# A change to a kernel

A Trainium2 kernel in raw Bass. Each change is traced through the code before it is run; then its result is given, and at the end why.

## The inputs

From the reference program:

~~~python
D_MODEL = 1024
BATCH = 1
SEQ = 512
DEPTH = 2
CTX_LEN = 256
GRID_W = 64
W_BRANCH = 512
N_BRANCH = 3
N_HEADS = 8
N_KV_HEADS = 2
GROUP = N_HEADS // N_KV_HEADS
HEAD_DIM = 64
ROPE_FREQS = HEAD_DIM // 4
ROPE_BASE = 10000.0
Q_BLOCK = 128
ATTN_SCALE = HEAD_DIM ** -0.5
HYENA_ORDER = 2
FILTER_EMB = 33
FILTER_BANDS = (FILTER_EMB - 1) // 2
FILTER_HIDDEN = 64
HYENA_TARGET = 1e-2
FAST_DECAY_PCT = 0.3
SLOW_DECAY_PCT = 1.5
MIN_DECAY = math.log(HYENA_TARGET) / SLOW_DECAY_PCT
MAX_DECAY = math.log(HYENA_TARGET) / FAST_DECAY_PCT
EPS = 1e-6
A_COLS = 4 * W_BRANCH
H_COLS = 4 * W_BRANCH
Q_COLS = N_HEADS * HEAD_DIM
KV_COLS = N_KV_HEADS * HEAD_DIM
H_OFF = A_COLS
C_OFF = H_OFF + H_COLS
K_OFF = C_OFF + Q_COLS
V_OFF = K_OFF + KV_COLS
Z_OFF = V_OFF + KV_COLS
G_OFF = Z_OFF + W_BRANCH
IN_COLS = G_OFF + N_BRANCH * D_MODEL
kernel_name = 'hybrid_conv_hyena_gqa_dit_block'
_drawn_inputs = setup_inputs
def setup_inputs(seed: int = 0) -> dict:
    key = jax.random.key(seed)
    ks = jax.random.split(key, 22)
    f32 = jnp.float32
    nrm = lambda k, shape, s: jax.random.normal(k, shape, f32) * s
    return {
        'x': nrm(ks[0], (BATCH, SEQ, D_MODEL), 1.0),
        'c': nrm(ks[1], (BATCH, D_MODEL), 1.0),
        'ctx': nrm(ks[2], (BATCH, CTX_LEN, D_MODEL), 1.0),
        'c_ctx': nrm(ks[3], (D_MODEL,), 1.0),
        'norm_g': 1.0 + nrm(ks[4], (DEPTH, D_MODEL), 0.02),
        'w_mod': nrm(ks[5], (DEPTH, D_MODEL, 3 * D_MODEL), 0.5 * D_MODEL ** -0.5),
        'b_mod': nrm(ks[6], (DEPTH, 3 * D_MODEL), 0.02),
        'w_in': nrm(ks[7], (DEPTH, D_MODEL, IN_COLS), D_MODEL ** -0.5),
        'conv_a': nrm(ks[8], (DEPTH, 3, W_BRANCH), 3 ** -0.5),
        'conv_h': nrm(ks[9], (DEPTH, 3, 3 * W_BRANCH), 3 ** -0.5),
        'filt_w1': nrm(ks[10], (DEPTH, FILTER_EMB, FILTER_HIDDEN), FILTER_EMB ** -0.5),
        'filt_b1': nrm(ks[11], (DEPTH, FILTER_HIDDEN), 0.02),
        'filt_w2': nrm(ks[12], (DEPTH, FILTER_HIDDEN, FILTER_HIDDEN), FILTER_HIDDEN ** -0.5),
        'filt_b2': nrm(ks[13], (DEPTH, FILTER_HIDDEN), 0.02),
        'filt_w3': nrm(ks[14], (DEPTH, FILTER_HIDDEN, HYENA_ORDER * 2 * W_BRANCH), FILTER_HIDDEN ** -0.5),
        'filt_b3': nrm(ks[15], (DEPTH, HYENA_ORDER * 2 * W_BRANCH), 0.02),
        'filt_freq': 1.0 + nrm(ks[16], (DEPTH, 2, FILTER_HIDDEN), 0.1),
        'hyena_bias': nrm(ks[17], (DEPTH, HYENA_ORDER, W_BRANCH), 0.5),
        'q_norm_g': 1.0 + nrm(ks[18], (DEPTH, HEAD_DIM), 0.02),
        'k_norm_g': 1.0 + nrm(ks[19], (DEPTH, HEAD_DIM), 0.02),
        'w_branch': nrm(ks[20], (DEPTH, N_BRANCH, W_BRANCH, D_MODEL), W_BRANCH ** -0.5),
        'w_out': nrm(ks[21], (DEPTH, D_MODEL, D_MODEL), D_MODEL ** -0.5),
    }
def setup_inputs(seed=0):
    import zlib
    import numpy as np
    out = dict(_drawn_inputs(seed))
    spreads = {}
    factors = {'ctx': 8.0,
     'c_ctx': 3.853,
     'norm_g': 7.014,
     'b_mod': 3.115,
     'filt_w1': 3.404,
     'filt_b1': 8.0,
     'filt_w2': 3.196,
     'filt_b2': 8.0,
     'filt_w3': 3.877,
     'filt_b3': 59.463,
     'filt_freq': 8.0,
     'q_norm_g': 64.0,
     'k_norm_g': 64.0}
    for name, (base, spread) in spreads.items():
        noise = np.random.default_rng([zlib.crc32(name.encode()), seed]).standard_normal(out[name].shape)
        drawn = base * np.exp(spread * noise) if base else spread * noise
        out[name] = __import__('jax').numpy.asarray(drawn.astype(out[name].dtype))
    for name, factor in factors.items():
        out[name] = (out[name] * factor).astype(out[name].dtype)
    return out
~~~

## The kernel

This version passes the check below. Parts that the changes do not touch are left out, as marked.

~~~python
import concourse.bass as bass
from concourse import mybir
from contextlib import ExitStack, contextmanager
D = 1024
KD = D // 128
SEQ, CTX = 512, 256
DEPTH = 2
WB = 512
CB = WB // 128
NH, NKV, HD = 8, 2, 64
FEMB, FHID = 33, 64
# ... lines 12 to 21 stand in the diff
V_NG, V_BM, V_CONV, V_HB, V_QG, V_KG, V_FIL = 0, 8, 32, 80, 88, 89, 90
NV = 94
C1, C2 = 6.28125, 0.0019350051879882812
# ... lines 25 to 27 left out
def build(nc, d_stream, d_mod, d_cc, d_x, d_ctx, d_vec, d_fw1, d_fw2, d_w3, d_feats, d_dec, d_tab, d_rope,
          d_x1, d_ctx1, d_out):
    f32, f32r = mybir.dt.float32, mybir.dt.float32r
    ACT, ALU, AX = mybir.ActivationFunctionType, mybir.AluOpType, mybir.AxisListType
    K = 1024
    BASE = 16512
    def at(name, shape, kb, dt=f32):
        return nc.alloc_sbuf_tensor_at(name, shape, dt, offset=BASE + int(kb * K))
# ... lines 36 to 52 left out
    mx = at("mx", [128, 32], 46.3125)
    knorm = at("knorm", [128, 2], 46.4375)
    nms = at("nms", [128, 2, 4], 46.5)
    nrs = at("nrs", [128, 2, 4], 46.53125)
# ... lines 57 to 65 stand in the diff
    mrow = at("mrow", [2, 6, 512], 171)
    traw = at("traw", [128, 4096], 191)
    feats = at("feats", [FEMB, SEQ], 85)
# ... lines 69 to 109 left out
    v_hi = at("v_hi", [128, 6, 128], 137, f32r)
    v_lo = at("v_lo", [128, 6, 128], 140, f32r)
    ropes = at("ropes", [128, 2, SEQ], 143)
    oT = at("oT", [128, CB, SEQ], 149)
    pt_hi = at("pt_hi", [128, 2, 6, 256], 157, f32r)
    pt_lo = at("pt_lo", [128, 2, 6, 256], 169, f32r)
    pb = at("pb", [128, 2, SEQ + CTX], 181)
    rb = at("rb", [128, 2, 256], 187)
    qraw = at("qraw", [128, 5, SEQ], 157)
# ... lines 119 to 132 stand in the diff
        def sem(name):
            return ctx.enter_context(nc.semaphore(name))
        s_raw = [sem(f"s_raw{b}") for b in range(RAW)]
# ... lines 136 to 148 left out
        class Job:
            def __init__(self, name, layer, who, full, first_unit):
# ... lines 151 to 160 left out
                steps, nt = NH * T, 6 if full else 2
                self.total = dict(xin=16 * (layer == 0 or who == 1), sq=8, msq=7, msd=1, ms=1, nmsd=1, nms=1, rt=1, rs=1, nrt=1, nrs=1, rbc=1, xt=8,  hh=8, hl=8,
                                  qraw=nt, rsx=1, qsq=nt - 1, qn=nt - 1, qbc=nt - 1)
                if full:
                    self.total.update(
                        fil=48, tab=16, dec=16, w3=32, rope=16 * (who == 0), xr=16, stored=16 * KD,
                        tabh=CB, tabl=CB, fm=2, fa=2, fs=2, eva=9 + 18, ze=2, cv=1 + 3 * CB, fva=2 * CB, fvd=2 * CB, pa=CB, ya=CB,
                        kgen=4 * T, kd=4 * T, kt=4 * T, kh=4 * T, kl=4 * T, kab=4 * T, ksum=4 * T, kn=4, kf=4 * FT, ke=4 * FT, kuse=4 * FT,
# ... lines 169 to 176 stand in the diff
                    key = self.prefix + n
                    if key not in sems:
# ... lines 179 to 181 left out
            def s(self, name):
                assert name in self.total, name
                return sems[self.prefix + name]
            def at(self, name, value):
                return self.s(name), value + self.base[name]
        u = 0
        jobs = []
        for name, layer, who, full in (("c0", 0, 1, True), ("x0", 0, 0, True), ("c1", 1, 1, False), ("x1", 1, 0, True)):
            jobs.append(Job(name, layer, who, full, u))
# ... lines 191 to 193 left out
        full_jobs = (c0, x0, x1_)
        before = {c0: None, x0: c0, c1: x0, x1_: x0}
# ... lines 196 to 201 stand in the diff
            def __call__(self, ins):
                self.n += 1
# ... lines 204 to 206 left out
            def loop(self, count, steps):
                start = self.n
                with self.eng.Fori(0, count, 1) as i:
                    self.at = i * steps
                    yield i
                    assert self.n - start == steps, (self.n - start, steps)
                self.at = 0
                self.n = start + steps * count
        def mm3(out, hi, lo, m_hi, m_lo, start, stop, shared=False):
            nc.tensor.matmul(out, hi, m_hi, start=start, stop=False, skip_group_check=shared)
            nc.tensor.matmul(out, hi, m_lo, start=False, stop=False, skip_group_check=shared)
            return nc.tensor.matmul(out, lo, m_hi, start=False, stop=stop, skip_group_check=shared)
        block = ctx.enter_context(nc.Block())
        @block.sync
        def _(sp):
            def unit(src, index, n, i=0, per=0):
                b = n % RAW
                if n >= RAW:
                    sp.wait_ge(s_lo, n - RAW + 1 + i * per)
                sp.dma_start(raw[:, b, :], src[bass.ds(index, 1)].rearrange("o p c -> p (o c)")).then_inc(s_raw[b], 16)
# ... lines 227 to 254 left out
        def _(pool):
# ... lines 256 to 267 left out
            def start(j):
                L, T, ly, prev = j.L, j.T, j.layer, before[j]
                if prev is not None:
                    pool.wait_ge(*prev.at("mg", KD))
# ... lines 272 to 275 left out
                if not j.full:
                    return
# ... lines 278 to 288 stand in the diff
            for j in full_jobs:
                L, T, ly = j.L, j.T, j.layer
                pool.wait_ge(*j.at("kgen", 2 * T))
                pool.dma_start(w3s[:, :, :], d_w3[ly, 1]).then_inc(j.s("w3"), 16)
                if j.who == 0:
                    pool.wait_ge(*j.at("fin", 4))
                    pool.dma_start(ropes[:, :, :], d_rope).then_inc(j.s("rope"), 16)
                pool.wait_ge(*j.at("oout", NH * T // 2))
# ... lines 297 to 301 left out
                dst = d_out if (ly == 1) else (d_x1, d_ctx1)[j.who]
                for d in range(KD):
                    pool.wait_ge(*j.at("xo", d + 1))
                    pool.dma_start(dst[:, d, :], xr[:, d, 0:L]).then_inc(j.s("stored"), 16)
        @block.scalar
        def _(act):
            chain = Chain(act, s_act)
            def split_hi(n, i=0, per=0):
                n += LEAD
                if n >= N_UNITS:
                    return
                act.wait_ge(s_raw[n % RAW], 16 * (n // RAW + 1) + i * (16 * per // RAW))
                if n >= RING:
                    act.wait_ge(s_used, n - RING + 1 + i * per)
                nc.scalar.activation(w_hi[:, n % RING, :], raw[:, n % RAW, :], ACT.Copy).then_inc(s_hi, 1)
            def used(n, i=0, per=0):
                act.wait_ge(s_used, n + 1 + i * per)
            def square(j, k):
                if j is x1_:
                    act.wait_ge(*x0.at("xo", k + 1))
# ... lines 322 to 325 left out
                nc.scalar.activation(sq[:, j.who, k % 2, 0:j.L], x_of(j)[:, k, 0:j.L], ACT.Square).then_inc(j.s("sq"), 1)
            def sine(j, layer):
                if layer == 1 and before[j] is not None:
                    act.wait_ge(*before[j].at("gl", KD))
                act.wait_ge(*j.at("fa", layer + 1))
                to = h1[:, 0:j.L] if layer == 0 else h2[0:FHID, 0:j.L]
                nc.scalar.activation(to, arg[:, 0:j.L], ACT.Sin).then_inc(j.s("fs"), 1)
            def root(j):
                act.wait_ge(*j.at("nms", 1))
                nc.scalar.activation(nrs[:, j.who, 0:j.T], nms[:, j.who, 0:j.T], ACT.Sqrt).then_inc(j.s("nrt"), 1)
            def modulate(j, k):
# ... lines 337 to 339 left out
                nc.scalar.activation(h_of(j)[0][:, k, 0:j.L], xt[:, j.who, k % 2, 0:j.L], ACT.Identity,
                                     bias=modv[:, j.layer, k, j.who:j.who + 1]).then_inc(j.s("hh"), 1)
# ... lines 342 to 374 left out
            for j in full_jobs:
                L, T, Lh, FT, ly, who = j.L, j.T, j.Lh, j.FT, j.layer, j.who
# ... lines 377 to 389 left out
                with act.Fori(0, 2, 1) as i:
                    for ti in range(9):
# ... lines 392 to 395 left out
                        bank = ps[:, ti % 8, 0:L]
# ... lines 397 to 399 left out
                        elif ti % 4 == 3:
                            nc.scalar.activation(szh[:, 0:L], bank, ACT.Silu).then_inc(j.s("eva"), 1)
                        else:
                            act.wait_ge(*j.at("cv", 6 * i + (3 * sub + 1)))
                            nc.scalar.activation(pads[:, 1 + ti % 4, 1:L + 1], bank, ACT.Copy).then_inc(j.s("eva"), 1)
                        if ti in (0, 4):
                            nc.scalar.activation(tab_hi[:, bass.ds(i * (2 * tw) + sub * tw, tw)], traw[:, bass.ds(i * (2 * tw) + sub * tw, tw)],
                                                 ACT.Copy).then_inc(j.s("tabh"), 1)
                if j is x1_:
                    head_roots(c1, 2 * c1.T, rsx_c)
                def gated(r, f):
# ... lines 411 to 413 left out
                    if f == 0:
                        used(n + 1)
                        if r:
                            act.wait_ge(*j.at("ya", r))
                        nc.scalar.activation(pa[:, 0:L], ps[:, 6, 0:L], ACT.Copy).then_inc(j.s("fva"), 1)
# ... lines 419 to 422 left out
                for r in range(4):
                    for tt in range(T):
                        act.wait_ge(*j.at("kt", r * T + tt + 1))
                        nc.scalar.activation(kp_hi[:, tt, :], kt[:, tt % 2, :], ACT.Copy).then_inc(j.s("kh"), 1)
# ... lines 427 to 433 left out
                    for ft in range(FT):
# ... lines 435 to 437 left out
                        nc.scalar.activation(e_sb[:, :], ps[:, 2 * ft, :], ACT.Copy).then_inc(j.s("ke"), 1)
# ... lines 439 to 444 left out
                    for ft in range(FT):
# ... lines 446 to 449 left out
                        nc.scalar.activation(e_sb[:, :], ps[:, 2 * ft, :], ACT.Copy).then_inc(j.s("ue"), 1)
# ... lines 451 to 455 left out
                        nc.scalar.activation(y_hi[:, :, :, :].rearrange("p a b c -> p (a b c)"),
                                             p1[:, :, :, :].rearrange("p a b c -> p (a b c)"), ACT.Copy).then_inc(j.s("yh"), 1)
                uq = j.u0 + U_QKV
# ... lines 459 to 464 stand in the diff
                    used(uq + U_Q + 2 * n + 1)
                    nc.scalar.activation(zs[:, n, 0:L], ps[:, (7, 2)[n], 0:L], ACT.Silu).then_inc(j.s("ze"), 1)
# ... lines 467 to 479 stand in the diff
                act.wait_ge(*j.at("vt", 1))
                nc.scalar.activation(v_hi[:, 0:j.kt, :].rearrange("p a c -> p (a c)"),
                                     ps[:, 0:2, :].rearrange("p a c -> p (a c)")[:, 0:j.nk], ACT.Copy).then_inc(j.s("vh"), 1)
                steps = NH * T
                def exps(s):
# ... lines 485 to 492 stand in the diff
                    grp, q = s // 2, s % 2
                    act.wait_ge(*j.at("tp", s + 1))
                    if grp >= 2:
                        act.wait_ge(*j.at("pv", grp - 1))
                    nc.scalar.activation(pt_hi[:, grp % 2, 0:j.kt, 128 * q:128 * q + 128],
                                         ps[:, 4:6, :].rearrange("p a c -> p (a c)")[:, 0:j.nk].rearrange("p (a c) -> p a c", c=128),
                                         ACT.Copy).then_inc(j.s("ph"), 1)
                def spread(grp):
# ... lines 501 to 508 stand in the diff
                        exps(s + 1)
# ... lines 510 to 534 stand in the diff
                    for nx in after[j]:
                        if nx is not x1_:
# ... lines 537 to 548 left out
        def _(dve):
            chain = Chain(dve, s_dve)
            V = nc.vector
            def split_lo(n, i=0, per=0):
                n += LEAD
                if n >= N_UNITS:
                    return
                dve.wait_ge(s_hi, n + 1 + i * per)
                V.tensor_tensor(w_lo[:, n % RING, :], raw[:, n % RAW, :], w_hi[:, n % RING, :].bitcast(f32), ALU.subtract)\
                 .then_inc(s_lo, 1)
            def used(n, i=0, per=0):
                dve.wait_ge(s_used, n + 1 + i * per)
# ... lines 561 to 568 left out
            def arguments(j, layer):
                L = j.L
                dve.wait_ge(*j.at("fm", layer + 1))
# ... lines 572 to 581 left out
                dve.wait_ge(*j.at("fa", layer + 1))
            def norm(j):
                T, w = j.T, j.who
                dve.wait_ge(*j.at("nmsd", 1))
                V.tensor_scalar(nms[:, w, 0:T], ps[:, (5, 7)[w], 0:T], 1.0 / D, EPS, ALU.mult, ALU.add).then_inc(j.s("nms"), 1)
                dve.wait_ge(*j.at("nms", 1))
                rsqrt(T, nrs[:, w], nms[:, w], nnu[:, w], j.at("nrt", 1), j.at("nrs", 1))
            def modulate(j, k):
                L, w, ly = j.L, j.who, j.layer
# ... lines 591 to 593 left out
                        dve.wait_ge(*j.at("xin", 16))
                if k >= 2:
# ... lines 596 to 601 stand in the diff
            def head_norms(j, n):
                dve.wait_ge(*j.at("msd", 1))
                V.tensor_scalar(ms[:, 0:n], ps[:, 5 if j is c1 else 6, 0:n], 1.0 / HD, EPS, ALU.mult, ALU.add).then_inc(j.s("ms"), 1)
                dve.wait_ge(*j.at("ms", 1))
                rsqrt(n, rs, ms, nu, j.at("rt", 1), j.at("rs", 1))
            def head_normed(j, m, rows, bank):
                dve.wait_ge(*j.at("qbc", m + 1))
                L = j.L
                dst = kx[:, SEQ:SEQ + L] if (m == 0 and j.who == 1) else qn[:, m, 0:L]
                c = V_KG if m == 0 else V_QG
                V.scalar_tensor_tensor(out=dst, in0=rows[:, m, 0:L], scalar=vec[:, j.layer, c:c + 1],
                                       in1=ps[:, bank, 0:L], op0=ALU.mult, op1=ALU.mult).then_inc(j.s("qn"), 1)
                dve.wait_ge(*j.at("qn", m + 1))
# ... lines 615 to 618 left out
            for ly in range(DEPTH):
                if ly == 1:
                    norm(c0)
                dve.wait_ge(s_mcol, ly + 1)
# ... lines 623 to 628 left out
            for j in full_jobs:
                L, T, Lh, FT, ly, who = j.L, j.T, j.Lh, j.FT, j.layer, j.who
# ... lines 631 to 640 left out
                if j.full:
# ... lines 642 to 648 left out
                    dve.sem_inc(j.s("cv"), 1)
                    def short_conv(kind, i, y, last=None):
                        w0, w1, w2 = [vec[:, ly, bass.ds(i + (V_CONV + (3 * kind + t) * CB), 1)] for t in range(3)]
                        row = pads[:, kind]
# ... lines 653 to 707 left out
                            V.tensor_tensor(y, y, pa[:, 0:L], ALU.mult).then_inc(j.s("ya"), 1)
                    dve.wait_ge(*j.at("dec", 16))
                    for r in range(4):
# ... lines 711 to 758 left out
                        for ft in range(FT):
# ... lines 760 to 771 left out
                            V.tensor_tensor(p1[:, 1, :, :], uu[:, 0, :, :], uu[:, 1, :, :], ALU.subtract).then_inc(j.s("eo"), 1)
# ... lines 773 to 781 left out
                        for ct in range(2):
# ... lines 783 to 787 left out
                            chain(V.scalar_tensor_tensor(out=z, in0=ps[:, 4 + ct, 0:L].rearrange("p (two i) -> p two i", two=2), scalar=knorm[:, ct:ct + 1],
                                                         in1=z, op0=ALU.mult, op1=ALU.add))
                            ins = V.tensor_tensor(u_row, z, by_parity(x12[:, o, c, 0:L]), ALU.mult)
# ... lines 791 to 795 left out
                dve.wait_ge(*j.at("ya", CB))
                uq = j.u0 + U_QKV
# ... lines 798 to 807 stand in the diff
                    chain(V.stream_shuffle(qsh[:, :, :], qn[:, :, :], mask))
# ... lines 809 to 815 stand in the diff
                for g in range(NKV):
                    rows = slice(64 * g, 64 * g + 64)
                    dve.wait_ge(*j.at("ksp", 2 * g + 2))
# ... lines 819 to 825 stand in the diff
                    dve.wait_ge(*j.at("ksp", 5 + e))
                    V.tensor_tensor(q_hl[other, e:NH:2, 0:L], src[rows, :, 0:L], q_hl[rows, e:NH:2, 0:L].bitcast(f32), ALU.subtract)\
                     .then_inc(j.s("ksl"), 1)
                dve.wait_ge(*j.at("vh", 1))
                V.tensor_tensor(v_lo[:, 0:j.kt, :].rearrange("p a c -> p (a c)"),
# ... lines 831 to 841 stand in the diff
                    dve.wait_ge(*j.at("ph", s + 1))
                    V.tensor_tensor(pt_lo[:, grp % 2, 0:j.kt, 128 * q:128 * q + 128],
                                    ps[:, 4:6, :].rearrange("p a c -> p (a c)")[:, 0:j.nk].rearrange("p (a c) -> p a c", c=128),
                                    pt_hi[:, grp % 2, 0:j.kt, 128 * q:128 * q + 128].bitcast(f32), ALU.subtract).then_inc(j.s("pl"), 1)
# ... lines 846 to 848 left out
                def out_of(grp):
                    h, q = grp // (T // 2), grp % (T // 2)
                    g = h // (NH // NKV)
                    rows = slice(64 * g, 64 * g + 64)
# ... lines 853 to 859 stand in the diff
                    if s + 1 < steps:
                        maxima(s + 1)
                    recip(s)
# ... lines 863 to 899 stand in the diff
                        split_lo(ug + U_G + 2 * d + half)
                    used(ug + U_G + 2 * d + 1)
                    V.scalar_tensor_tensor(out=xr[:, d, 0:L], in0=ps[:, d % 4, 0:L], scalar=modv[:, ly, 2 * KD + d, who:who + 1],
                                           in1=xr[:, d, 0:L], op0=ALU.mult, op1=ALU.add).then_inc(j.s("xo"), 1)
                    for nx in after[j]:
                        if nx.full and d == 1:
                            dve.wait_ge(*j.at("gl", KD))
# ... lines 907 to 913 left out
        def _(pe):
# ... lines 915 to 917 left out
            def unit(n, out, m_hi, m_lo, first, last, i=0, per=0):
                w_ready(n, i, per)
                for k in range(4):
                    hi = w_hi[:, n % RING, 128 * k:128 * k + 128]
                    lo = w_lo[:, n % RING, 128 * k:128 * k + 128]
                    ins = mm3(out, hi, lo, m_hi(k), m_lo(k), first and k == 0, last and k == 3)
                ins.then_inc(s_used, 1)
            def tile(n, out, a_hi, a_lo, i=0, per=0):
                for half in range(2):
                    unit(n + half, out, lambda k: a_hi(4 * half + k), lambda k: a_lo(4 * half + k), half == 0, half == 1, i, per)
# ... lines 928 to 961 left out
            for n in range(DEPTH * KD):
                ly, k = n // KD, n % KD
# ... lines 964 to 986 left out
            for j in full_jobs:
                L, T, Lh, FT, ly, who = j.L, j.T, j.Lh, j.FT, j.layer, j.who
                H = lambda k: h_hi[:, k, 0:L]
                Hl = lambda k: h_lo[:, k, 0:L]
# ... lines 991 to 997 left out
                if j.full:
# ... lines 999 to 1035 left out
                    for r in range(4):
# ... lines 1037 to 1050 left out
                        if j is x1_ and r == 0:
                            pe.wait_ge(*c1.at("rsx", 1))
                            head_rows(c1, 0, rsx_c, 4)
                            pe.wait_ge(*c1.at("qn", 1))
# ... lines 1055 to 1085 left out
                uq = j.u0 + U_QKV
                nm = 5
                for ti in range(6):
                    tile(uq + 2 * ti, ps[:, ti, 0:L], H, Hl)
                pe.wait_ge(*j.at("fvd", 2 * CB))
                head_squares(j, nm, qsq, 6)
                pe.wait_ge(*j.at("fva", 2 * CB))
# ... lines 1093 to 1108 stand in the diff
                steps = NH * T
                def scores(s):
                    h, q = s // T, s % T
                    g = h // (NH // NKV)
# ... lines 1113 to 1122 stand in the diff
                def transposes(s):
                    pe.wait_ge(*j.at("ex", s + 1))
                    if s >= 1:
                        pe.wait_ge(*j.at("pl", s))
                    for t in range(j.kt):
                        ins = nc.tensor.transpose(ps[:, 4 + t // 4, 128 * (t % 4):128 * (t % 4) + 128],
# ... lines 1129 to 1166 stand in the diff
                        pe.wait_ge(*j.at("xo", d - 3))
                    for half in range(2):
                        if d == 0:
                            pe.wait_ge(*j.at("gl", 4 * half + 4))
                        unit(ug + U_G + 2 * d + half, ps[:, d % 4, 0:L], lambda k: H(4 * half + k), lambda k: Hl(4 * half + k),
                             half == 0, half == 1)
# ... lines 1173 to 1186 left out
def _tables(L):
# ... lines 1188 to 1191 left out
    T, Lh = L // 128, L // 2
    FT = Lh // 128
# ... lines 1194 to 1212 left out
    tab = np.concatenate([fwd, inv], axis=1).astype(f)
# ... lines 1214 to 1222 left out
        for half in range(2):
# ... lines 1224 to 1227 left out
def kernel(x, c, ctx, c_ctx, norm_g, w_mod, b_mod, w_in, conv_a, conv_h, filt_w1, filt_b1, filt_w2, filt_b2, filt_w3, filt_b3,
# ... lines 1229 to 1233 left out
    def rows(v):
        return A(v).reshape(-1, 128).T
    def tile_units(w, c0):
        t = A(w)[:, c0:c0 + 128].reshape(-1, 4, 128, 128)
        return list(t.transpose(0, 2, 1, 3).reshape(-1, 128, UW))
# ... lines 1239 to 1241 left out
    QO, KO, VO, ZO, GO = 4096, 4608, 4736, 4864, 5376
    stream, mod, vec, w3 = [], [], [], []
    for l in range(DEPTH):
        units = []
        for group in ((HV, HX1, HX2, HZ), (CA, XA, BA, ZA)):
            for n in range(CB):
                for c0 in group:
                    units += tile_units(w_in[l], c0 + 128 * n)
                if group[0] == HV and n % 2 == 1:
                    units += tile_units(w_in[l], ZO + 128 * (2 + n // 2))
        for c0 in (KO, VO, QO, QO + 128, QO + 256, QO + 384):
# ... lines 1253 to 1262 stand in the diff
        mod += list(A(w_mod)[l].reshape(KD, 128, 3 * D))
        v = np.zeros((128, NV), np.float32)
        v[:, V_NG:V_NG + 8] = rows(norm_g[l])
        v[:, V_BM:V_BM + 24] = rows(b_mod[l])
        for kind in range(4):
            for t in range(3):
                taps = A(conv_a)[l, t] if kind == 0 else A(conv_h)[l, t, WB * (kind - 1):WB * kind]
                v[:, V_CONV + (3 * kind + t) * CB:V_CONV + (3 * kind + t + 1) * CB] = rows(taps)
# ... lines 1271 to 1298 left out
~~~

## The check

Each version is built for the chip and then run in the instruction-level simulator with its race detector on. The run must end, and the outputs must be finite and agree with the reference within bounds. A version can fail by a data race, a semaphore race, a deadlock, NaN or inf, wrong values, a read of memory that it has not written, or a refusal by the build. The simulator fills memory that was never written with NaN and refuses most reads of bytes that still belong to an earlier tile.

## Change 1, to the kernel above

~~~diff
--- before.py
+++ after.py
@@ -12,10 +12,12 @@
 EPS = 1e-6
 SCALE = HD ** -0.5
 UW = 512
-RAW, RING, LEAD = 9, 6, 4
-U_H, U_A, U_Q, U_Z, U_G, U_O = 2 * 18, 4 * 8, 12, 4, 8 * 9, 16
+RAW, RING, LEAD = 6, 6, 4
+U_H, U_A, U_Q, U_Z, U_E, U_G, U_O = 2 * 18, 4 * 8, 12, 4, 8 * 3, 8 * 6, 16
 U_QKV = U_H + U_A
-U_GATES = U_QKV + U_Q + U_Z
+U_FIRST = U_QKV + U_Q + U_Z
+U_GATES = U_FIRST + U_E
+E_EARLY = 2
 U_LAYER = U_GATES + U_G + U_O
 LOOP = 18
 MODS = 6
@@ -57,9 +59,11 @@
     nnu = at("nnu", [128, 2, 4], 46.5625)
     kx = at("kx", [128, SEQ + CTX], 47)
     vx = at("vx", [128, SEQ + CTX], 50)
+    ya_hi = [at(f"ya_hi{n}", [128, SEQ], kb, f32r) for n, kb in enumerate((12, 14, 16, 147))]
     h_hi = at("h_hi", [128, KD, SEQ], 53, f32r)
     h_lo = at("h_lo", [128, KD, SEQ], 69, f32r)
     ya = at("ya", [128, CB, SEQ], 85)
+    ya_lo = at("ya_lo", [128, CB, SEQ], 85, f32r)
     vb = at("vb", [128, CB, SEQ], 93)
     zs = at("zs", [128, CB, SEQ], 101)
     mw = [at(f"mw{n}", [128, 3 * D], kb) for n, kb in enumerate((53, 65, 97, 145, 157, 195))]
@@ -119,14 +123,14 @@
     qsq = at("qsq", [128, 5, SEQ], 167)
     rsx = at("rsx", [128, 10 * 4, HD], 167)
     qn = at("qn", [128, 5, SEQ], 177)
-    qsh = at("qsh", [128, 5, SEQ], 187)
-    qr = at("qr", [128, CB, SEQ], 197)
-    b_hi = at("b_hi", [128, 3, CB, SEQ], 109, f32r)
-    b_lo = at("b_lo", [128, 3, CB, SEQ], 133, f32r)
-    mg = at("mg", [128, KD, SEQ], 157)
+    qsh = at("qsh", [128, 5, SEQ], 157)
+    b_hi = at("b_hi", [128, 2, CB, SEQ], 109, f32r)
+    b_lo = at("b_lo", [128, 2, CB, SEQ], 125, f32r)
+    mg = at("mg", [128, KD, SEQ], 189)
+    te = at("te", [128, SEQ], 205)
     xr = at("xr", [128, KD, SEQ], 173)
-    sg = at("sg", [128, 3, SEQ], 189)
-    tg = at("tg", [128, 2, SEQ], 195)
+    sg = at("sg", [128, 2, SEQ], 157)
+    tg = at("tg", [128, 2, SEQ], 161)
     ctx = ExitStack()
     with ctx:
         ps = ctx.enter_context(nc.psum_tensor("ps", [128, 8, 512], f32))
@@ -169,8 +173,8 @@
                         ut=2 * T, uh=2 * T, ul=2 * T, uf=4 * FT, ue=4 * FT, uuse=4 * FT, eo=4 * FT, yh=4 * FT, yl=4 * FT,
                         yi=4 * FT, fin=4, qr=1, ksp=6, ksl=6, vt=1, vh=1, vl=1,
                         qk=steps, mx=steps, ex=steps, rd=steps, tp=steps, ph=steps, pl=steps,
-                        rt2=steps // 2, rb=steps // 2, pv=steps // 2, oout=steps // 2, yc=1, bh=3, bl=3,
-                        sg=3 + 3 * KD, pm=3 + 3 * KD, mg=KD, gh=KD, gl=KD, xo=KD)
+                        rt2=steps // 2, rb=steps // 2, pv=steps // 2, oout=steps // 2, yc=1, bh=CB + 2, bl=CB + 2, et=KD, em=KD,
+                        sg=2 + 2 * KD, pm=2 + 2 * KD, mg=KD, gh=KD, gl=KD, xo=KD)
                 self.prefix = "" if full else f"{name}_"
                 self.base = {}
                 for n, v in self.total.items():
@@ -196,6 +200,12 @@
         after = {c0: (x0,), x0: (c1, x1_), x1_: ()}
         x_of = lambda j: xr if j is x1_ else xb
         h_of = lambda j: (hc_hi, hc_lo) if j is c1 else (h_hi, h_lo)
+        def scores_at(j, s, k0, k1):
+            o = (SEQ + CTX) * (s % 2)
+            return ps[:, 0:3, :].rearrange("p a c -> p (a c)")[:, o + k0:o + k1]
+        def first_units(j, s):
+            steps, n = NH * j.T, U_E - 3 * E_EARLY
+            return range(3 * E_EARLY + n * s // steps, 3 * E_EARLY + n * (s + 1) // steps)
         class Chain:
             def __init__(self, eng, s):
                 self.eng, self.sem, self.n, self.at = eng, s, 0, 0
@@ -278,11 +288,11 @@
                 pool.dma_start(feats[:, 0:L], d_feats[j.who]).then_inc(j.s("fil"), 16)
                 pool.dma_start(fw1[:, :], d_fw1[ly]).then_inc(j.s("fil"), 16)
                 pool.dma_start(fw2[:, :], d_fw2[ly]).then_inc(j.s("fil"), 16)
-                pool.dma_start(traw[:, 0:j.TW], d_tab[j.who]).then_inc(j.s("tab"), 16)
                 if prev is not None:
                     pool.wait_ge(*prev.at("gl", KD))
                 else:
                     pool.wait_ge(s_mused, DEPTH * KD)
+                pool.dma_start(traw[:, 0:j.TW], d_tab[j.who]).then_inc(j.s("tab"), 16)
                 pool.dma_start(dec[:, 0:T, :], d_dec[j.who]).then_inc(j.s("dec"), 16)
                 pool.dma_start(w3s[:, :, :], d_w3[ly, 0]).then_inc(j.s("w3"), 16)
             start(c0)
@@ -459,6 +469,9 @@
                 nm = 5
                 for ti in range(6):
                     out_of_psum(j, ti, uq, qraw, qsq)
+                    if ti < CB:
+                        act.wait_ge(*j.at("ya", ti + 1))
+                        nc.scalar.activation(ya_hi[ti][:, 0:L], ya[:, ti, 0:L], ACT.Copy).then_inc(j.s("bh"), 1)
                 def gate_of_attention(n):
                     for half in range(2):
                         split_hi(uq + U_Q + 2 * n + half)
@@ -467,13 +480,23 @@
                 head_roots(j, 2 * nm * T, rsx)
                 gate_of_attention(0)
                 gate_of_attention(1)
+                def first_branch(e):
+                    d, q = e // 3, e % 3
+                    split_hi(j.u0 + U_FIRST + e)
+                    if q == 2:
+                        used(j.u0 + U_FIRST + e - 1)
+                        if d:
+                            act.wait_ge(*j.at("em", d))
+                        nc.scalar.activation(te[:, 0:L], ps[:, 3, 0:L], ACT.Tanh, scale=0.5).then_inc(j.s("et"), 1)
+                for e in range(3 * E_EARLY):
+                    first_branch(e)
                 act.wait_ge(*j.at("qr", 1))
                 for g in range(NKV):
                     rows = slice(64 * g, 64 * g + 64)
                     for half in range(2):
                         nc.scalar.activation(k_hi[64 * half:64 * half + 64, g, 0:j.nk], kx[rows, j.k0:j.k0 + j.nk], ACT.Copy)\
                           .then_inc(j.s("ksp"), 1)
-                src = qr if who == 0 else qn[:, 1:5, :]
+                src = qn[:, 1:5, :]
                 for e in range(2):
                     rows = slice(64 * e, 64 * e + 64)
                     nc.scalar.activation(q_hl[rows, e:NH:2, 0:L], src[rows, :, 0:L], ACT.Copy).then_inc(j.s("ksp"), 1)
@@ -485,8 +508,7 @@
                     act.wait_ge(*j.at("mx", s + 1))
                     if s >= 2:
                         act.wait_ge(*j.at("tp", s - 1))
-                    b = 2 * (s % 2)
-                    nc.scalar.activation(pb[:, s % 2, 0:j.nk], ps[:, b:b + 2, :].rearrange("p a c -> p (a c)")[:, 0:j.nk],
+                    nc.scalar.activation(pb[:, s % 2, 0:j.nk], scores_at(j, s, 0, j.nk),
                                          ACT.Exp, bias=nmx[:, s:s + 1], scale=SCALE, accum_out=den[:, s:s + 1])\
                       .then_inc(j.s("ex"), 1)
                 def hi_of_p(s):
@@ -501,8 +523,7 @@
                     act.wait_ge(*j.at("rt2", grp + 1))
                     if grp >= 2:
                         act.wait_ge(*j.at("oout", grp - 1))
-                    b = 6 + grp % 2
-                    nc.scalar.activation(rb[:, grp % 2, :], ps[:, b, 256:512], ACT.Copy).then_inc(j.s("rb"), 1)
+                    nc.scalar.activation(rb[:, grp % 2, :], ps[:, 5, 256:512], ACT.Copy).then_inc(j.s("rb"), 1)
                 exps(0)
                 for s in range(steps):
                     if s + 1 < steps:
@@ -510,25 +531,26 @@
                     hi_of_p(s)
                     if s % 2 == 1 and s >= 3:
                         spread(s // 2 - 1)
+                    for e in first_units(j, s):
+                        first_branch(e)
                 spread(steps // 2 - 1)
-                for n, src in enumerate((ya, vb, zs)):
-                    if n == 2:
+                for n, src in enumerate((vb, zs)):
+                    if n == 1:
                         act.wait_ge(*j.at("yc", 1))
                     nc.scalar.activation(b_hi[:, n, :, 0:L], src[:, :, 0:L], ACT.Copy).then_inc(j.s("bh"), 1)
                 ug = j.u0 + U_GATES
-                act.sem_inc(j.s("sg"), 3)
-                with act.Fori(0, KD // 2, 1) as i:
-                    for m in range(6):
-                        n = m % 3
+                act.sem_inc(j.s("sg"), 2)
+                with act.Fori(0, KD, 1) as i:
+                    for n in range(2):
                         for half in range(2):
-                            split_hi(ug + 3 * m + half, i, LOOP)
-                        used(ug + 3 * m + 1, i, LOOP)
-                        act.wait_ge(*j.at("pm", 6 * i + (m + 1)))
-                        nc.scalar.activation(sg[:, n, 0:L], ps[:, n, 0:L], ACT.Sigmoid).then_inc(j.s("sg"), 1)
-                        split_hi(ug + 3 * m + 2, i, LOOP)
+                            split_hi(ug + 3 * n + half, i, 6)
+                        used(ug + 3 * n + 1, i, 6)
+                        act.wait_ge(*j.at("pm", 2 * i + (n + 1)))
+                        nc.scalar.activation(sg[:, n, 0:L], ps[:, n, 0:L], ACT.Tanh, scale=0.5).then_inc(j.s("sg"), 1)
+                        split_hi(ug + 3 * n + 2, i, 6)
                 for k in range(KD):
                     act.wait_ge(*j.at("mg", k + 1))
-                    nc.scalar.activation(h_hi[:, k, 0:L], mg[:, k, 0:L], ACT.Copy).then_inc(j.s("gh"), 1)
+                    nc.scalar.activation(h_hi[:, k, 0:L], mg[:, k, 0:L], ACT.Copy, scale=0.5).then_inc(j.s("gh"), 1)
                 for d in range(KD):
                     for half in range(2):
                         split_hi(ug + U_G + 2 * d + half)
@@ -596,6 +618,12 @@
                     dve.wait_ge(*j.at("hl", k - 1))
                 V.scalar_tensor_tensor(out=xt[:, w, k % 2, 0:L], in0=x_of(j)[:, k, 0:L], scalar=gain[:, ly, k, w:w + 1],
                                        in1=ps[:, (4, 7)[w], 0:L], op0=ALU.mult, op1=ALU.mult).then_inc(j.s("xt"), 1)
+                if k:
+                    modulate_low(j, k - 1)
+                if k == KD - 1:
+                    modulate_low(j, k)
+            def modulate_low(j, k):
+                L, w, ly = j.L, j.who, j.layer
                 dve.wait_ge(*j.at("hh", k + 1))
                 V.scalar_tensor_tensor(out=h_of(j)[1][:, k, 0:L], in0=xt[:, w, k % 2, 0:L], scalar=modv[:, ly, k, w:w + 1],
                                        in1=h_of(j)[0][:, k, 0:L].bitcast(f32), op0=ALU.add, op1=ALU.subtract).then_inc(j.s("hl"), 1)
@@ -798,10 +826,28 @@
                 nm = 5
                 for n in range(U_Q + U_Z):
                     split_lo(uq + n)
+                    if n % 2 == 1 and n // 2 < CB:
+                        k = n // 2
+                        dve.wait_ge(*j.at("bh", k + 1))
+                        V.tensor_tensor(ya_lo[:, k, 0:L], ya[:, k, 0:L], ya_hi[k][:, 0:L].bitcast(f32), ALU.subtract).then_inc(j.s("bl"), 1)
                     if n == U_Q - 1:
                         head_norms(j, 2 * nm * T)
+                def first_product(d):
+                    used(j.u0 + U_FIRST + 3 * d + 2)
+                    dve.wait_ge(*j.at("et", d + 1))
+                    V.scalar_tensor_tensor(out=mg[:, d, 0:L], in0=te[:, 0:L], scalar=1.0, in1=ps[:, 7, 0:L], op0=ALU.add, op1=ALU.mult)\
+                     .then_inc(j.s("em"), 1)
+                def first_branch(e):
+                    split_lo(j.u0 + U_FIRST + e)
+                    if e % 3 == 0 and e // 3 > E_EARLY:
+                        first_product(e // 3 - 1)
+                for e in range(3):
+                    first_branch(e)
                 for m in range(nm):
                     head_normed(j, m, qraw, m % 2)
+                first_product(0)
+                for e in range(3, 3 * E_EARLY):
+                    first_branch(e)
                 if who == 0:
                     dve.wait_ge(*j.at("rope", 16))
                     mask = [(p + 16) % 32 for p in range(32)]
@@ -809,7 +855,7 @@
                     chain(V.tensor_tensor(qn[:, :, :], qn[:, :, :], ropes[:, 0:1, :].to_broadcast([128, 5, SEQ]), ALU.mult))
                     chain(V.tensor_tensor(qsh[:, :, :], qsh[:, :, :], ropes[:, 1:2, :].to_broadcast([128, 5, SEQ]), ALU.mult))
                     chain(V.tensor_tensor(kx[:, 0:SEQ], qn[:, 0, :], qsh[:, 0, :], ALU.add))
-                    V.tensor_tensor(qr[:, :, :], qn[:, 1:5, :], qsh[:, 1:5, :], ALU.add).then_inc(j.s("qr"), 1)
+                    V.tensor_tensor(qn[:, 1:5, :], qn[:, 1:5, :], qsh[:, 1:5, :], ALU.add).then_inc(j.s("qr"), 1)
                 else:
                     V.memset(nu[:, 0:1], 0.0).then_inc(j.s("qr"), 1)
                 dve.wait_ge(*j.at("qr", 1))
@@ -819,7 +865,7 @@
                     for half in range(2):
                         V.tensor_tensor(k_lo[64 * half:64 * half + 64, g, 0:j.nk], kx[rows, j.k0:j.k0 + j.nk],
                                         k_hi[rows, g, 0:j.nk].bitcast(f32), ALU.subtract).then_inc(j.s("ksl"), 1)
-                src = qr if who == 0 else qn[:, 1:5, :]
+                src = qn[:, 1:5, :]
                 for e in range(2):
                     rows = slice(64 * e, 64 * e + 64)
                     other = slice(64 - 64 * e, 128 - 64 * e)
@@ -831,11 +877,12 @@
                                 ps[:, 0:2, :].rearrange("p a c -> p (a c)")[:, 0:j.nk],
                                 v_hi[:, 0:j.kt, :].rearrange("p a c -> p (a c)").bitcast(f32), ALU.subtract).then_inc(j.s("vl"), 1)
                 dve.wait_ge(*j.at("vl", 1))
+                for d in range(1, E_EARLY):
+                    first_product(d)
                 steps = NH * T
                 def maxima(s):
                     dve.wait_ge(*j.at("qk", s + 1))
-                    b = 2 * (s % 2)
-                    chain(V.tensor_reduce(mx[:, s:s + 1], ps[:, b:b + 2, :].rearrange("p a c -> p (a c)")[:, 0:j.nk], AX.X, ALU.max))
+                    chain(V.tensor_reduce(mx[:, s:s + 1], scores_at(j, s, 0, j.nk), AX.X, ALU.max))
                     V.tensor_scalar(nmx[:, s:s + 1], mx[:, s:s + 1], -SCALE, None, ALU.mult).then_inc(j.s("mx"), 1)
                 def lo_of_p(s):
                     grp, q = s // 2, s % 2
@@ -853,7 +900,7 @@
                     to = slice(64 * (h % 2), 64 * (h % 2) + 64)
                     dve.wait_ge(*j.at("pv", grp + 1))
                     dve.wait_ge(*j.at("rb", grp + 1))
-                    V.tensor_tensor(oT[to, h // 2, 256 * q:256 * q + 256], ps[rows, 6 + grp % 2, 0:256], rb[rows, grp % 2, :], ALU.mult)\
+                    V.tensor_tensor(oT[to, h // 2, 256 * q:256 * q + 256], ps[rows, 6, 256 * (grp % 2):256 * (grp % 2) + 256], rb[rows, grp % 2, :], ALU.mult)\
                      .then_inc(j.s("oout"), 1)
                 maxima(0)
                 for s in range(steps):
@@ -863,37 +910,42 @@
                     lo_of_p(s)
                     if s % 2 == 1 and s >= 3:
                         out_of(s // 2 - 1)
+                    for e in first_units(j, s):
+                        first_branch(e)
                 out_of(steps // 2 - 1)
                 dve.wait_ge(*j.at("oout", steps // 2))
-                for n, src in enumerate((ya, vb, zs)):
-                    if n == 2:
+                first_product(KD - 1)
+                dve.wait_ge(*j.at("em", KD))
+                for n, src in enumerate((vb, zs)):
+                    if n == 1:
                         dve.wait_ge(*j.at("ze", 2))
                         V.tensor_tensor(zs[:, :, 0:L], oT[:, :, 0:L], zs[:, :, 0:L], ALU.mult).then_inc(j.s("yc"), 1)
                         dve.wait_ge(*j.at("yc", 1))
-                    dve.wait_ge(*j.at("bh", n + 1))
+                    dve.wait_ge(*j.at("bh", CB + n + 1))
                     V.tensor_tensor(b_lo[:, n, :, 0:L], src[:, :, 0:L], b_hi[:, n, :, 0:L].bitcast(f32), ALU.subtract).then_inc(j.s("bl"), 1)
                 ug = j.u0 + U_GATES
-                dve.sem_inc(j.s("pm"), 3)
-                dve.wait_ge(*j.at("bl", 3))
-                with chain.loop(KD // 2, 2) as i:
-                    for m in range(6):
-                        n, d = m % 3, i * 2 + m // 3
-                        row = mg[:, bass.ds(d, 1), 0:L].rearrange("p o l -> p (o l)")
+                dve.sem_inc(j.s("pm"), 2)
+                dve.wait_ge(*j.at("bl", CB + 2))
+                with chain.loop(KD, 1) as i:
+                    row = mg[:, bass.ds(i, 1), 0:L].rearrange("p o l -> p (o l)")
+                    for n in range(2):
                         for q in range(3):
-                            split_lo(ug + 3 * m + q, i, LOOP)
-                        used(ug + 3 * m + 2, i, LOOP)
-                        dve.wait_ge(*j.at("sg", 6 * i + (m + 4)))
-                        dst = row if n == 0 else tg[:, n - 1, 0:L]
-                        V.tensor_tensor(dst, sg[:, n, 0:L], ps[:, 3 + n, 0:L], ALU.mult).then_inc(j.s("pm"), 1)
-                        dve.wait_ge(*j.at("pm", 6 * i + (m + 4)))
-                        if n == 1:
-                            chain(V.tensor_tensor(row, row, tg[:, 0, 0:L], ALU.add))
-                        if n == 2:
-                            V.tensor_tensor(row, row, tg[:, 1, 0:L], ALU.add).then_inc(j.s("mg"), 1)
-                            dve.wait_ge(*j.at("mg", i * 2 + (m // 3 + 1)))
+                            split_lo(ug + 3 * n + q, i, 6)
+                        used(ug + 3 * n + 2, i, 6)
+                        dve.wait_ge(*j.at("sg", 2 * i + (n + 3)))
+                        V.scalar_tensor_tensor(out=tg[:, n, 0:L], in0=sg[:, n, 0:L], scalar=1.0, in1=ps[:, 4 + n, 0:L], op0=ALU.add, op1=ALU.mult)\
+                         .then_inc(j.s("pm"), 1)
+                        dve.wait_ge(*j.at("pm", 2 * i + (n + 3)))
+                        ins = V.tensor_tensor(row, row, tg[:, n, 0:L], ALU.add)
+                        if n == 0:
+                            chain(ins)
+                        else:
+                            ins.then_inc(j.s("mg"), 1)
+                            dve.wait_ge(*j.at("mg", i + 1))
                 for k in range(KD):
                     dve.wait_ge(*j.at("gh", k + 1))
-                    V.tensor_tensor(h_lo[:, k, 0:L], mg[:, k, 0:L], h_hi[:, k, 0:L].bitcast(f32), ALU.subtract).then_inc(j.s("gl"), 1)
+                    V.scalar_tensor_tensor(out=h_lo[:, k, 0:L], in0=mg[:, k, 0:L], scalar=0.5, in1=h_hi[:, k, 0:L].bitcast(f32),
+                                           op0=ALU.mult, op1=ALU.subtract).then_inc(j.s("gl"), 1)
                 dve.wait_ge(*j.at("xr", 16))
                 for d in range(KD):
                     for half in range(2):
@@ -1093,16 +1145,35 @@
                 tile(uq + U_Q, ps[:, 7, 0:L], H, Hl)
                 pe.wait_ge(*j.at("qraw", 6))
                 tile(uq + U_Q + 2, ps[:, 2, 0:L], H, Hl)
+                pe.wait_ge(*j.at("ze", 1))
+                def first_branch(e):
+                    d, q = e // 3, e % 3
+                    n = j.u0 + U_FIRST + e
+                    if q == 2:
+                        pe.wait_ge(*j.at("bl", CB))
+                        if d:
+                            pe.wait_ge(*j.at("em", d))
+                        unit(n, ps[:, 7, 0:L], lambda k: ya_hi[k][:, 0:L], lambda k: ya_lo[:, k, 0:L], True, True)
+                    else:
+                        if d and q == 0:
+                            pe.wait_ge(*j.at("et", d))
+                        unit(n, ps[:, 3, 0:L], lambda k: H(4 * q + k), lambda k: Hl(4 * q + k), q == 0, q == 1)
+                for e in range(2):
+                    first_branch(e)
                 pe.wait_ge(*j.at("rsx", 1))
                 for m in range(nm):
                     if m >= 2:
                         pe.wait_ge(*j.at("qn", m - 1))
                     head_rows(j, m, rsx, m % 2)
+                    if m == 1:
+                        first_branch(2)
                 pe.wait_ge(*j.at("qn", nm))
                 for t in range(j.kt):
                     ins = nc.tensor.transpose(ps[:, t // 4, 128 * (t % 4):128 * (t % 4) + 128],
                                               vx[:, j.k0 + 128 * t:j.k0 + 128 * t + 128], ident[:, :])
                 ins.then_inc(j.s("vt"), 1)
+                for e in range(3, 3 * E_EARLY):
+                    first_branch(e)
                 pe.wait_ge(*j.at("vl", 1))
                 pe.wait_ge(*j.at("ksl", 6))
                 pe.wait_ge(*j.at("ze", 2))
@@ -1113,10 +1184,11 @@
                     if s >= 2:
                         pe.wait_ge(*j.at("ex", s - 1))
                     lhs = q_hl[:, h, 128 * q:128 * q + 128]
-                    for b, (k0, k1) in enumerate(((0, min(512, j.nk)), (512, j.nk))):
+                    cut = (512, 256)[s % 2]
+                    for k0, k1 in ((0, min(cut, j.nk)), (cut, j.nk)):
                         if k1 <= k0:
                             continue
-                        out = ps[:, 2 * (s % 2) + b, 0:k1 - k0]
+                        out = scores_at(j, s, k0, k1)
                         MM(out, lhs, k_hi[:, g, k0:k1], start=True, stop=False)
                         ins = MM(out, lhs, k_lo[:, g, k0:k1], start=False, stop=True)
                     ins.then_inc(j.s("qk"), 1)
@@ -1129,38 +1201,39 @@
                                                   pb[:, s % 2, 128 * t:128 * t + 128], ident[:, :])
                     ins.then_inc(j.s("tp"), 1)
                 def values(grp):
-                    bank = 6 + grp % 2
+                    half = 256 * (grp % 2)
                     if grp >= 2:
                         pe.wait_ge(*j.at("oout", grp - 1))
                     pe.wait_ge(*j.at("pl", 2 * grp + 2))
                     pe.wait_ge(*j.at("rd", 2 * grp + 2))
                     for q in range(2):
                         s = 2 * grp + q
-                        ins = nc.tensor.transpose(ps[:, bank, 256 + 128 * q:256 + 128 * q + 128],
+                        ins = nc.tensor.transpose(ps[:, 5, 256 + 128 * q:256 + 128 * q + 128],
                                                   rden[:, s:s + 1].to_broadcast([128, 128]), ident[:, :])
                     ins.then_inc(j.s("rt2"), 1)
                     pe.wait_ge(*j.at("rb", grp + 1))
                     for t in range(j.kt):
-                        ins = mm3(ps[:, bank, 0:256], v_hi[:, t, :], v_lo[:, t, :], pt_hi[:, grp % 2, t, :], pt_lo[:, grp % 2, t, :],
+                        ins = mm3(ps[:, 6, half:half + 256], v_hi[:, t, :], v_lo[:, t, :], pt_hi[:, grp % 2, t, :], pt_lo[:, grp % 2, t, :],
                                   t == 0, t == j.kt - 1)
                     ins.then_inc(j.s("pv"), 1)
                 scores(0)
                 for s in range(steps):
                     if s + 1 < steps:
                         scores(s + 1)
+                    for e in first_units(j, s):
+                        first_branch(e)
                     transposes(s)
                     if s % 2 == 1 and s >= 3:
                         values(s // 2 - 1)
                 values(steps // 2 - 1)
                 ug = j.u0 + U_GATES
-                with pe.Fori(0, KD // 2, 1) as i:
-                    for m in range(6):
-                        n = m % 3
-                        pe.wait_ge(*j.at("sg", 6 * i + (m + 1)))
-                        tile(ug + 3 * m, ps[:, n, 0:L], H, Hl, i, LOOP)
-                        pe.wait_ge(*j.at("pm", 6 * i + (m + 1)))
-                        pe.wait_ge(*j.at("bl", n + 1))
-                        unit(ug + 3 * m + 2, ps[:, 3 + n, 0:L], lambda k: b_hi[:, n, k, 0:L], lambda k: b_lo[:, n, k, 0:L], True, True, i, LOOP)
+                with pe.Fori(0, KD, 1) as i:
+                    for n in range(2):
+                        pe.wait_ge(*j.at("sg", 2 * i + (n + 1)))
+                        tile(ug + 3 * n, ps[:, n, 0:L], H, Hl, i, 6)
+                        pe.wait_ge(*j.at("pm", 2 * i + (n + 1)))
+                        pe.wait_ge(*j.at("bl", CB + n + 1))
+                        unit(ug + 3 * n + 2, ps[:, 4 + n, 0:L], lambda k: b_hi[:, n, k, 0:L], lambda k: b_lo[:, n, k, 0:L], True, True, i, 6)
                 pe.wait_ge(*j.at("mg", KD))
                 for d in range(KD):
                     if d >= 4:
@@ -1253,10 +1326,11 @@
             units += tile_units(w_in[l], c0)
         for n in range(2):
             units += tile_units(w_in[l], ZO + 128 * n)
-        for d in range(KD):
-            for n in range(3):
-                units += tile_units(w_in[l], GO + 1024 * n + 128 * d)
-                units += tile_units(w_branch[l, n], 128 * d)
+        for branches in ((0,), (1, 2)):
+            for d in range(KD):
+                for n in branches:
+                    units += tile_units(w_in[l], GO + 1024 * n + 128 * d)
+                    units += tile_units(w_branch[l, n], 128 * d)
         for d in range(KD):
             units += tile_units(w_out[l], 128 * d)
         stream.append(np.stack(units))
~~~

### Trace

1. The hunks, in order.
 - Constants: `RAW` 9→6; `U_E`=24, `U_G`=48, `U_FIRST`, `E_EARLY`=2.
 - Buffers: `ya_hi` at 12/14/16/147, `ya_lo` over `ya`, `qsh` to 157, `qr` dropped, `b_hi`/`b_lo` cut to two branches, `mg` to 189, `te` at 205, `sg`/`tg` to 157/161.
 - Totals: `bh`, `bl` = CB+2; new `et`, `em`; `sg`, `pm` = 2+2*KD.
 - `scores_at` (PSUM banks 0-2) and `first_units`.
 - Pool: the `traw` load moves behind the `gl` wait.
 - ACT: `ya_hi` copies, `first_branch`, exps through `scores_at`, `spread` from bank 5, Tanh gates, a 0.5 scale.
 - DVE: `modulate_low` deferred, `ya_lo`, `first_product`, in-place `qn`, bank 6 halves, new gate loop.
 - PE: `first_branch` (banks 3 and 7), a score cut, `values` in banks 5 and 6, new gate loop.
 - Host: the weight order.

2. Units. The old layer is 36+32+12+4+72+16=172; the new one is 36+32+12+4+24+48+16=172. The host emits 8 triples for branch 0, then 8×2 triples, matching `U_E` and `U_G`. In loops `16 * per // RAW` needs `per` divisible by 6: 18 gives 48 and 6 gives 16. Slots `n % 6` stay fixed across trips. The counts agree.

3. Space. `te` ends at 16512+207*1024=228480 bytes, below 229376 (the Trainium skill's SBUF page gives 224 KiB active). The old `mw` at 195 already ended at 207.

4. Do the moved buffers overwrite live data? `qsh` 157-167 lies on `qraw`; the shuffle follows all five `head_normed` calls on DVE, each waiting on `qn`. `ropes` ends at 147, so `ya_hi[3]` at 147-149 sits before `oT`. `pt_lo` (169-181) and `pb` (181-187) lie on `qn`, but PE waits `ksl` 6 before any score, after `qn`'s last reader. `sg`/`tg` lie on `pt_hi`; PE's `values` precede the gate units whose `s_used` ACT awaits. `mg` and `te` lie on `traw` (191-207); the next `traw` load now waits `prev.at("gl", KD)`, after the last read of `mg`. The owner of kb 12-18 is in left-out lines; `RAW` dropping by 3 slots of 2 KiB frees exactly 6 KiB.

5. Is `ya_lo` over `ya` safe? ACT writes `ya_hi[k]` after `ya` k+1; DVE waits `bh` k+1, then writes over what it reads, element for element. PE waits `bl` CB before the first `q == 2` unit. Closed.

6. Early `first_branch` by hand. PE unit 0 needs the split called with U_FIRST-4, already done. ACT e=4 splits unit 8, needing unit 2 used; PE issues it after `m == 1`, before needing `qn` 1. ACT e=5 splits unit 9, needing unit 3 used; PE reaches that after `qn` 5, which DVE gives without e=5. Unit 5 waits `em` 1, from `first_product(0)`, which needs only unit 2 and `et` 1. No cycle.

7. Could a step hold both e=3d-1 and e=3d? PE would then wait `et` before `transposes(s)`, while ACT gives it after `hi_of_p(s)`. For c0, 16 steps share 18 units: `18*s//16` jumps by two only at s=7 (e=13,14) and s=15 (e=22,23). Both pairs are q=1 and q=2. For x, 32 steps hold at most one each. Unit 14 waits `em` 4, given by DVE at e=12, one step earlier. Unit 23 waits `em` 7, given at e=21. No deadlock.

8. The gate loop. Initial `sg`=`pm`=2. Trip 0: PE waits `sg` 1, 2; DVE waits `sg` 3, 4. Trip 7: DVE waits 17, 18, and the total is 18. PE's wait `2*i+n+1` covers the previous trip's read of bank n. One chain call per trip agrees with `chain.loop(KD, 1)`.

9. Values. (tanh(z/2)+1)·p is 2·sigmoid(z)·p, and 0.5 is applied to both `h_hi` and `h_lo`. Right arithmetic. `modulate_low(k-2)` ran within `modulate(k-1)`, so the wait `hl` k-1 in `modulate(k)` can be met; its last two halves run at KD-1.

10. Score banks. With nk=768 (`SEQ + CTX`), even s covers 0-767: bank 0 and bank 1 columns 0-255. Odd s covers 768-1535: bank 1 columns 256-511 and bank 2. The cuts 512 and 256 keep each matmul in one bank, and bytes are disjoint. The question is whether anything keeps engines apart in bank 1. PE issues `scores(0)`, then `scores(1)`; its only wait, `ex` s-1, starts at s=2. After `qk` 1, DVE's `maxima(0)` reads bank 1 while PE writes `scores(1)` into bank 1. No semaphore orders them. Middle trip: `scores(5)` waits `ex` 4, steps 0-3, so step 4's bank 1 half may still be read by DVE or ACT. The last, `scores(31)`, waits `ex` 30, leaving step 30 open. Before, the pairs 0-1 and 2-3 were separate.

11. Bank 5. `transposes(s)` writes columns 0-255 for kt=6, and ACT's `hi_of_p(s)` reads them after `tp`. At s=3 PE goes on to `values(0)`, which waits only `pl` 2 and `rd` 2, and writes bank 5 columns 256-511 while ACT or DVE may read step 3's columns. Same shape.

12. Bank 6. `values(grp)` waits `oout` grp-1, so `out_of(grp-1)` may be reading the other half while PE writes. The old `6 + grp % 2` kept these in two banks. Within bank 6 each accumulation group closes before the next opens, so sums survive the bit clearing.

13. The Trainium skill's PSUM page says two engines in one bank and quadrant at once raise PSUM_COLLISION even at disjoint columns, and asks for semaphores by bank. All 128 partitions are touched in bank 1, so quadrants do not separate the accesses.

14. Weighing. Memory reuse, unit order, deadlock and arithmetic close. What remains is bank sharing in banks 1, 5 and 6, met first in x0's first scores, unordered on every schedule. The bytes are disjoint, so a detector that goes by bytes alone would see nothing; that is the chief doubt. The forecast is a PSUM bank conflict.

Verdict before the run: it fails with a data race (chance of passing: 46 in 100).

### Result

The version failed with a data race.

~~~text
PsumBankConflict: PSUM bank conflict (core 0): PE WRITE(ps) and the earlier DVE READ(ps) both use PSUM bank 6, partitions 64-95, and nothing orders them: the earlier instruction is DVE instruction #440 and engine PE is only synchronized with DVE instructions through #439.
Prior Instruction I-5075 : DVE TensorTensor wait:S[s_rb]>=7 out=[dt.float32@oT_136_set+1536:[[2048, 64], [1, 256]]] in=[dt.float32@ps_set+265216:[[4096, 64], [1, 256]], dt.float32@rb_140_set+32768:[[512, 64], [1, 256]]] op=AluOpType.mult  update:S[s_oout]++1
Current Instruction I-10547 :  PE Matmult wait:S[s_rb]>=8 out=[dt.float32@ps_set+3328:[[4096, 128], [1, 256]]] in=[dt.float32r@pt_hi_137_set+1536:[[3072, 128], [1, 256]], dt.float32r@v_hi_133_set:[[768, 128], [1, 128]]] start_tensor_calc=True stop_tensor_calc=False tile_size=(128, 128) tile_position=(0, 0) 
~~~

## Trying a fix

Step 12 found it. DVE #440 (`s_rb` ≥ 7) is c0's `out_of(6)`; the matmul (`s_rb` ≥ 8) is `values(7)`, whose `oout` wait of 6 omits that read. PE must wait for `oout` 7; steps 10 and 11 show the same slip in banks 1 and 5.

~~~diff
--- before.py
+++ after.py
@@ -1186,7 +1186,10 @@
                     lhs = q_hl[:, h, 128 * q:128 * q + 128]
                     cut = (512, 256)[s % 2]
-                    for k0, k1 in ((0, min(cut, j.nk)), (cut, j.nk)):
+                    spans = ((0, min(cut, j.nk)), (cut, j.nk))
+                    for b, (k0, k1) in enumerate(spans[::-1] if s % 2 else spans):
                         if k1 <= k0:
                             continue
+                        if b and s:
+                            pe.wait_ge(*j.at("ex", s))
                         out = scores_at(j, s, k0, k1)
                         MM(out, lhs, k_hi[:, g, k0:k1], start=True, stop=False)
@@ -1203,7 +1206,7 @@
                 def values(grp):
                     half = 256 * (grp % 2)
-                    if grp >= 2:
-                        pe.wait_ge(*j.at("oout", grp - 1))
-                    pe.wait_ge(*j.at("pl", 2 * grp + 2))
+                    if grp >= 1:
+                        pe.wait_ge(*j.at("oout", grp))
+                    pe.wait_ge(*j.at("pl", min(2 * grp + 4, steps)))
                     pe.wait_ge(*j.at("rd", 2 * grp + 2))
                     for q in range(2):
~~~

`oout` `grp` covers bank 6. Bank 1's part of `scores(s)` comes last, behind `exps(s - 1)`; bank 5 waits for `lo_of_p` of the step just transposed. Each awaited instruction needs only earlier PE work, so no cycle appears, and the last group's `pl` count is capped at `steps`. The remaining risk is a fault in x0 or later that the stop in c0 hid, perhaps resting on left-out buffers. Chance of passing: 77 in 100.

The patched version passed the check.

The pass confirms the three waits together; none was tested alone, and no chip ran it. They cure the fault by order. "PE must wait" is too strong: separate banks would also do. Step 10 is only partly right. The patch gives up the overlap of bank 1's scores with the previous step's readers, and of the `rden` transposes with `lo_of_p`; several waits, such as `oout` before the last group, repeat order already there.

## Why change 1 failed

The rule is in the message and in the Trainium skill's PSUM page: bank and quadrant decide, not bytes. Before the change `6 + grp % 2` kept neighbouring groups in two banks, so a reuse wait two groups back was enough.

By that page, if the two accesses overlap in time on a chip, it raises PSUM_COLLISION and the colliding read mostly returns wrong data. Not run.

The trace in hindsight. The forecast was right. Steps 12 and 13 decided it.

Step 12 is too broad: "`out_of(grp-1)` may be reading the other half" holds only for the final `values` call. For the others `pl`, through `transposes`, already orders it, since DVE queues `out_of(grp-1)` before the `lo_of_p` that PE awaits.

Step 14's "met first in x0's first scores" is false: c0's last group in bank 6 came first. Its "unordered on every schedule" fails for bank 6's earlier groups, and for bank 1 at the odd scores from `scores(5)` on.

Step 11 and step 10's first case, `scores(1)` against `maxima(0)`, follow from the printed waits for x0 if it has 768 keys, as the buffer sizes suggest (the lines that set `nk` and `kt` are left out), but the failing run stopped before them; the patched version orders both.

Step 10's middle and last cases are false. Before `scores(5)` PE passes `values(0)`, whose `rb` 1 comes from `spread(0)`; ACT queues that after `exps(4)`, which waits `mx` 5, so step 4's reads are over. `values(13)` and `exps(30)` close step 30 before `scores(31)` in the same way. An even case such as `scores(6)` against step 5 does stay open, because no `values` call stands between `scores(5)` and `scores(6)`.

Step 4's kb 12-18 rested on left-out lines. The result settles step 14's doubt: the detector goes by bank, though the bytes are disjoint.

To carry over. When a change moves uses of separate PSUM banks into one bank, check that something orders each pair of accesses by different engines in the same quadrant. Where alternating banks become halves of one bank, recount each reuse wait for a distance of one instead of two, and do so for the drained last group, where the loop's other waits may no longer help.
